# A change to a kernel

A Trainium2 kernel in Tile for eight cores. Each change is traced through the code before it is run; then its result is given, and at the end why.

## The inputs

From the reference program:

~~~python
D_MODEL = 1024
BATCH = 1
SEQ = 512
DEPTH = 2
N_META = 16
BLOCK = 128
WINDOW = 128
ATT_HEADS = 8
ATT_KV_HEADS = 2
HEAD_DIM = 64
SSM_HEADS = 16
SSM_HEAD_DIM = 64
SSM_INNER = SSM_HEADS * SSM_HEAD_DIM
SSM_GROUPS = 2
SSM_STATE = 64
SSM_CONV = 4
CONF_DIM = D_MODEL
CONF_KERNEL = 31
D_FF = 4 * D_MODEL
EPS = 1e-6
LN_EPS = 1e-5
Q_W = ATT_HEADS * HEAD_DIM
KV_W = ATT_KV_HEADS * HEAD_DIM
BC_W = SSM_GROUPS * SSM_STATE
XBC_W = SSM_INNER + 2 * BC_W
S_Q = Q_W
S_K = S_Q + KV_W
S_V = S_K + KV_W
S_Z = S_V + SSM_INNER
S_XBC = S_Z + XBC_W
IN_W = S_XBC + SSM_HEADS
MIX_W = Q_W + SSM_INNER
N_EVEN = (DEPTH + 1) // 2
N_ODD = DEPTH // 2
FRONT_PAD = BLOCK - N_META
kernel_name = "hybrid_swa_ssd_conformer_trunk"
~~~

The reference program's inputs, by name, type and shape, before any split over the cores:

~~~text
x: bfloat16 [1, 512, 1024]
meta_tokens: bfloat16 [16, 1024]
mix_norm_even: bfloat16 [1, 1024]
w_in: bfloat16 [1, 1024, 3088]
ssm_conv_w: bfloat16 [1, 4, 1280]
ssm_conv_b: bfloat16 [1, 1280]
dt_bias: bfloat16 [1, 16]
a_log: bfloat16 [1, 16]
d_skip: bfloat16 [1, 16]
ssm_norm_w: bfloat16 [1, 1024]
q_norm: bfloat16 [1, 64]
k_norm: bfloat16 [1, 64]
sinks: bfloat16 [1, 8]
w_out: bfloat16 [1, 1536, 1024]
mix_norm_odd: bfloat16 [1, 1024]
pw1_w: bfloat16 [1, 1024, 2048]
pw1_b: bfloat16 [1, 2048]
dw_w: bfloat16 [1, 31, 1024]
dw_b: bfloat16 [1, 1024]
ln_g: bfloat16 [1, 1024]
ln_b: bfloat16 [1, 1024]
pw2_w: bfloat16 [1, 1024, 1024]
pw2_b: bfloat16 [1, 1024]
mlp_norm: bfloat16 [2, 1024]
w_up: bfloat16 [2, 1024, 4096]
w_down: bfloat16 [2, 4096, 1024]
~~~

## The kernel

This version passes the check below. Parts that the changes do not touch are left out, as marked.

~~~python
import numpy as np
import ml_dtypes
import concourse.bass as bass
from concourse import mybir
BF = mybir.dt.bfloat16
F32 = mybir.dt.float32
AF = mybir.ActivationFunctionType
OP = mybir.AluOpType
AX = mybir.AxisListType
EPS = 1e-6
LN_EPS = 1e-5
NEG = -1e30
# ... lines 13 to 33 left out
C_ID, C_TRI, C_SEL, C_DIST = 0, 128, 256, 512
# ... lines 35 to 66 left out
R_CWX, R_CWB, R_CBX, R_CBB, R_SN, R_QK, R_GO, R_GM = 0, 4, 8, 9, 10, 11, 12, 13
R_BA, R_BG, R_DWB, R_LNG, R_LNB, R_P2B, R_DW = 15, 16, 17, 18, 19, 20, 21
# ... lines 69 to 71 left out
def kernel(tc, ins, outs):
    nc = tc.nc
    out = outs[0]
    V, S, T, P, D = nc.vector, nc.scalar, nc.tensor, nc.gpsimd, nc.sync
# ... lines 76 to 84 left out
    with ExitStack() as es:
        W = es.enter_context(tc.sbuf_pool(name="wts", bufs=1))
        K = es.enter_context(tc.sbuf_pool(name="keep", bufs=1))
        X = es.enter_context(tc.sbuf_pool(name="tmp", bufs=2))
        RX = es.enter_context(tc.sbuf_pool(name="rx", bufs=3))
        PM = es.enter_context(tc.psum_pool(name="pm", bufs=3))
        PY = es.enter_context(tc.psum_pool(name="py", bufs=1))
        PA = es.enter_context(tc.psum_pool(name="pa", bufs=2))
        PS = es.enter_context(tc.psum_pool(name="ps", bufs=2))
        def dbg(name, ap, shape, dt):
            if DBG:
                t = nc.dram_tensor("dbg_" + name, list(shape), dt)
                nc.sync.dma_start(out=t[tuple(slice(None) for _ in shape)], in_=ap)
# ... lines 98 to 104 stand in the diff
        S.dma_start(out=xt[64:80, :], in_=ins["meta_tokens"][:, :])
        ct = W.tile([128, C_END], BF, name="ct")
        S.dma_start(out=ct[:, 0:256], in_=ctab[:, 0:256])
        gT = K.tile([128, 8], BF, name="gT")
        S.dma_start(out=gT[:], in_=ins["mix_norm_even"][0].rearrange("(k p) -> p k", p=128))
        dw_in = K.tile([31, 128], BF, name="dw_in")
        S.dma_start(out=dw_in[:], in_=ins["dw_w"][0])
        ident = ct[:, C_ID:C_ID + 128]
        tri = ct[:, C_TRI:C_TRI + 128]
# ... lines 114 to 120 left out
        sel2 = W.tile([16, 2, 128], F32, name="sel2")
# ... lines 122 to 127 left out
        S.add_instruction(mybir.InstLoadActFuncSet(act_func_set_id=6, name=nc.get_next_instruction_name(), engine=S.engine))
        def power(o, i, scale, p, bias=None):
# ... lines 130 to 133 left out
        def warm(n, behind=None, cols=512):
            wps = PA.tile([128, 512], F32, name="at", tag="at")
# ... lines 136 to 140 left out
        def beat(f):
            def g(*a, **k):
                m = f(*a, **k)
                beats.append(m)
                return m
            return g
# ... lines 147 to 151 left out
        win = W.tile([128, 8, 578], BF, name="win", tag="win")
# ... lines 153 to 157 left out
        def load_win(idx, gate=None):
            for o, src, w in [offs[i] for i in idx]:
                d = D.dma_start(out=win[:, :, o:o + w], in_=wi[:, :, bass.ds(src, w)])
                if gate is not None:
# ... lines 162 to 168 stand in the diff
        V.tensor_scalar(ssx[:, 2:3], ssx[:, 1:2], 1.0 / 1024, EPS, OP.mult, OP.add)
        power(ssx[:, 3:4], ssx[:, 0:1], 1.0 / 1024, -0.5, bias=ssx[:, 2:3])
        dgx = K.tile([80, 2, 80], BF, name="dgx")
        V.tensor_scalar(dgx[:, 0, :], ident[0:80, 0:80], ssx[:, 3:4], None, OP.mult)
        V.scalar_tensor_tensor(dgx[:, 1, :], ident[0:80, 0:80], ssx[:, 3:4], dgx[:, 0, :], OP.mult, OP.subtract)
# ... lines 174 to 178 left out
        uT = [K.tile([128, 8, 272], BF, name="uTA", tag="partA"), K.tile([128, 8, 256], BF, name="uTB", tag="partB")]
# ... lines 180 to 182 left out
        for i in range(2):
            for j in range(2):
                v_up = V.tensor_tensor(fl[i][:, 4 * j:4 * j + 4, :], up[j][:, :, 32 * i:32 * i + 32], gain_k(j, 32), OP.mult)
        for j in range(2):
            V.tensor_tensor(uT[0][:, 4 * j:4 * j + 4, 0:16], up[j][:, :, 64:80], gain_k(j, 16), OP.mult)
        turn = []
# ... lines 189 to 256 left out
        wup = [W.tile([128, 8, 512], BF, name="wup0"), None]
# ... lines 258 to 261 left out
        def load_mlp(L, i):
            for j in range(4):
                L.append(D.dma_start(out=wup[i][:, 2 * j:2 * j + 2, :], in_=ins["w_up"][i, j * 256:j * 256 + 256, :].rearrange("(k p) f -> p k f", p=128)))
            for j in range(4):
                L.append(D.dma_start(out=wdn[i][:, j:j + 1, :], in_=ins["w_down"][i, j * 128:j * 128 + 128, :].rearrange("(m p) f -> p m f", p=128)))
        def late_loads():
# ... lines 268 to 286 left out
        def paced(L, depth, gate=None):
            for i, d in enumerate(L):
                if i >= depth:
                    after(d, L[i - depth], sync=True)
                elif gate is not None:
                    after(d, gate, sync=True)
# ... lines 293 to 299 left out
        pc = K.tile([128, 24], F32, name="pc")
        after(V.tensor_copy(pc[:, 0:15], pp[:, 0:15]), v_up)
        def col(r):
            return pc[:, r:r + 1]
        V.tensor_scalar(pc[0:64, R_QK:R_QK + 1], pc[0:64, R_QK:R_QK + 1], 0.125, None, OP.mult)
        cdx = K.tile([128, 9, 128], BF, name="cdx")
        for i in (4, 5, 6, 7, 0, 1, 2, 3):
            cdx_last = V.tensor_scalar(cdx[:, i, :], ident, col(R_CWX + i), None, OP.mult)
        after(V.tensor_copy(spf[:, 4:5], sp[:, 4:5]), v_up)
# ... lines 309 to 314 stand in the diff
                V.tensor_copy(bias[:, o + 16:o + 17], sp[:, 4:5])
            sk = K.tile([32, 1], F32, name="sk")
            V.tensor_tensor(sk[:], spf[0:32, 4:5], ident[0:32, 16:17], OP.mult)
            V.tensor_scalar(bias[0:32, D_TM:D_TM + 272], bias[0:32, D_TM:D_TM + 272], sk[:], None, OP.add)
        pc2 = K.tile([128, 6], F32, name="pc2")
        dwd = K.tile([128, 31, 128], BF, name="dwd")
        gl = K.tile([128, 30 + 528], BF, name="gl")
        V.memset(gl[:, 0:30], 0.0)
        def conv_taps():
            pw = PS.tile([128, 64], BF, name="pp", tag="sd")
# ... lines 325 to 333 left out
        xraw = K.tile([128, 3 + 528], BF, name="xraw")
        braw = K.tile([128, 3 + 528], BF, name="braw")
# ... lines 336 to 344 left out
        def residual():
            hp = PM.tile([128, 528], BF, name="hp", tag="mm")
            T.transpose(hp[:, 0:16], xm[:], ident[0:16, 0:16])
            for b in range(4):
                T.transpose(hp[:, 16 + b * 128:144 + b * 128], xr[:, b, :], ident)
            for h in H:
                h.h = X.tile([128, h.nt], F32, name=f"h0{h.s}", tag="hx" + h.s)
                S.copy(h.h[:], hp[:, h.t0:h.t0 + h.nt])
        def sigmoid_of(e, o):
            S.activation(o, e, AF.Exp, scale=-1.0)
# ... lines 355 to 367 stand in the diff
            nt, u = h.nt, uT[h.i]
            ps = PM.tile([128, 272], F32, name="mm", tag="mm")
            for k in range(8):
                m = T.matmul(ps[:, 0:nt], lhsT=win[:, k, o:o + 128], rhs=u[:, k, :], start=k == 0, stop=k == 7)
            return ps[:, 0:nt]
        def stage_qk(h):
            nt, u, s = h.nt, uT[h.i], h.s
            nb = len(h.blk)
# ... lines 376 to 385 stand in the diff
            if h.i == 0:
                V.tensor_copy(kM[:, 0:16], kT[:, 0:16])
                h.kT_op = kT_op
        def stage_vdt(h):
            nt, u, s = h.nt, uT[h.i], h.s
            nb = len(h.blk)
            h.dt = K.tile([128, 3, 2], F32, name="dt" + s)
            h.ahl = K.tile([128, 3, 4], BF, name="ahl" + s)
            if h.i == 0:
                V.memset(h.dt[:, 0, :], 0.0)
            pvt = PM.tile([128, 512], F32, name="mm", tag="mm")
            pv = pvt[:, 0:66 * nb].rearrange("p (b f) -> p b f", b=nb)
            for c, (o, L) in enumerate(h.blk):
                for k in range(8):
                    T.matmul(pv[0:L, c, :], lhsT=u[:, k, o:o + L], rhs=win[:, k, 512:578], start=k == 0, stop=k == 7)
            if h.i == 0:
                S.copy(vt[0:16, 0, 0:64], pv[0:16, 0, 0:64])
# ... lines 403 to 413 stand in the diff
            V.tensor_copy(h.ahl[:, 0:nb, 0:2], ad)
            h.dt_op = V.tensor_tensor(h.ahl[:, 0:nb, 2:4], ad, h.ahl[:, 0:nb, 0:2], OP.subtract)
        def stage_bc(h):
# ... lines 417 to 448 stand in the diff
            nm = K.tile([128, 3], BF, name="nm" + s)
            for c, (o, L) in enumerate(h.blk):
                b = h.b0 + c
                q = h.qT[:, o:o + L]
                kc = kT[:, h.t0 + o:h.t0 + o + L]
# ... lines 454 to 460 left out
                sc = PA.tile([128, 512], F32, name="at", tag="at")
                T.matmul(sc[0:L, 0:n], lhsT=ident[0:L, 0:L], rhs=bias[0:L, bo:bo + n], start=True, stop=True)
                f = 0
                for kk, m in pieces:
# ... lines 465 to 470 stand in the diff
            else:
                T.matmul(sm[0:17, 0:nt].rearrange("p (c f) -> p c f", c=2), lhsT=ident[0:17, 0:17],
                         rhs=bias[0:17, D_TM + 144:D_TM + 272].unsqueeze(1).to_broadcast([17, 2, 128]), start=True, stop=True)
            T.matmul(sm[0:17, 0:nt], lhsT=kM[:], rhs=h.qT[:, 0:nt], start=False, stop=True, skip_group_check=True)
# ... lines 475 to 481 left out
            sT = PA.tile([128, 512], F32, name="at", tag="at")
            if h.i == 0:
                T.matmul(sT[:, 0:384], lhsT=ident, rhs=bias[:, D_TC - 128:D_TC + 256], start=True, stop=True)
            else:
                T.matmul(sT[:, 0:512].rearrange("p (c f) -> p c f", c=2), lhsT=ident,
                         rhs=bias[:, D_TC:D_TC + 256].unsqueeze(1).to_broadcast([128, 2, 256]), start=True, stop=True)
            for i, (c, o, p) in enumerate(slots):
# ... lines 489 to 494 stand in the diff
                beat(T.matmul)(sm[0:17, o:o + L], lhsT=nm[0:L, c:c + 1].to_broadcast([L, 17]), rhs=ident[0:L, 0:L],
                         start=False, stop=True, skip_group_check=True)
                if npc:
                    T.matmul(sT[:, f:f + 128 * npc].rearrange("p (c f) -> p c f", c=npc), lhsT=nm[:, c:c + 1].to_broadcast([128, 128]),
                             rhs=ident.unsqueeze(1).to_broadcast([128, npc, 128]), start=False, stop=True, skip_group_check=True)
                    f += 128 * npc
            pT = X.tile([128, 512], BF, name="pT", tag="pT")
# ... lines 502 to 507 stand in the diff
                beat(T.matmul)(ov[:, o:o + 128], lhsT=vt[:, h.b0 + c - p, :], rhs=pT[:, i * 128:i * 128 + 128],
                         start=False, stop=True, skip_group_check=True)
# ... lines 510 to 515 stand in the diff
            ag(s, h.rxa[:], h.att[:, 0:nt])
            dbg("att" + s, h.att[:, 0:nt], [64, nt], BF)
            dbg("q" + s, h.qT[:, 0:nt], [64, nt], BF)
        def stage_decay(h):
# ... lines 520 to 549 stand in the diff
            T.matmul(y[:, 0:nt], lhsT=cdx[:, 8, :], rhs=h.xs[:, 0:nt], start=True, stop=True)
            groups = [[0], [1, 2]] if h.i == 0 else [[0, 1]]
            for g in groups:
                nc_ = len(g)
                L = h.blk[g[0]][1]
                o0 = h.blk[g[0]][0]
# ... lines 556 to 602 stand in the diff
                    if not (h.i == 1 and i == nc_ - 1):
# ... lines 604 to 609 stand in the diff
            S.mul(h.mx[:, 0:nt], yz[:, 0:nt], col(R_SN))
# ... lines 611 to 622 stand in the diff
                    after(m, behind)
                pay = K.tile([1, n], BF, name="py" + nm)
                S.copy(pay[:], ps[0:1, 0:n])
                return pay[:]
            rx = K.tile([8, n], BF, name="ry" + nm)
            return rx, make
        def row_power(rx, n, lhsT, scale, p, tag):
            ps = PA.tile([128, 512], F32, name="at", tag="at")
# ... lines 631 to 634 left out
        def send_h(h, pay, nm, behind=None):
            n = pay.shape[1]
            h.rx = RX.tile([128, 8, n], BF, name="rh" + nm, tag="rx" + h.s)
            h.rq, make = ssq_rows(h.h[:], n, nm, behind)
            ag(h.s, h.rx[:], pay[:], rows=(h.rq[:], make))
        def stage_wout(h):
            nt = h.nt
            pa = PM.tile([128, 272], F32, name="mm", tag="mm")[:, 0:nt]
# ... lines 643 to 649 stand in the diff
                for r in range(4):
                    T.matmul(ps[g], lhsT=wos[:, 4 * g + r, :], rhs=h.rxs[:, 4 * g + r, :], start=r == 0, stop=r == 3)
            h.wout = rb, ps
        def stage_fin(h, nm, gain, behind=None):
            nt = h.nt
            rb, ps = h.wout
            V.tensor_tensor(rb[0][:, 0:nt], rb[0][:, 0:nt], ps[0], OP.mult)
            V.tensor_tensor(h.h[:], h.h[:], rb[0][:, 0:nt], OP.add)
            hg = X.tile([128, 272], F32, name="hg", tag="hg")[:, 0:nt]
            V.tensor_scalar(hg, h.h[:], gain, None, OP.mult)
            V.tensor_tensor(rb[1][:, 0:nt], rb[1][:, 0:nt], ps[1], OP.mult)
            pay = K.tile([128, nt], BF, name="ph" + nm)
            V.scalar_tensor_tensor(pay[:], rb[1][:, 0:nt], gain, hg, OP.mult, OP.add)
            V.tensor_tensor(h.h[:], h.h[:], rb[1][:, 0:nt], OP.add)
            dbg("h1" + h.s, h.h[:], [128, h.nt], F32)
            send_h(h, pay, nm, behind)
# ... lines 666 to 674 stand in the diff
                for k in range(8):
                    mu = T.matmul(ps, lhsT=wup[layer][:, k, m * 128:(m + 1) * 128], rhs=h.rx[:, k, :], start=k == 0, stop=k == 7)
                    h.up_last = mu
                    if k == 0 and m == ms[0] and behind is not None:
                        after(mu, behind)
                rl = X.tile([128, 272], F32, name="rl", tag="rl")
                if m % 2 == 0:
                    S.activation(rl[:, 0:n], ps, AF.Relu)
                    S.activation(a[:, m, 0:n], rl[:, 0:n], AF.Square)
# ... lines 684 to 689 stand in the diff
            for d in range(8):
                ps = psum_mm(d)[:, 0:n]
                for m in range(4):
                    T.matmul(ps, lhsT=wdn[layer][:, m, d * 128:(d + 1) * 128], rhs=a[:, m, 0:n], start=m == 0, stop=m == 3)
                if d % 2 == 0:
# ... lines 695 to 700 stand in the diff
        def stage_res(h, n, nm, gain, nm2):
            red, rbs = h.red, h.rbs
            hg = X.tile([128, 272], F32, name="hg", tag="hg")[:, 0:n]
            S.mul(hg, h.h[:], gain)
            t = X.tile([128, 272], F32, name="t", tag="t")
            ps = psum_mm(0)[:, 0:n]
            for r in range(8):
                h.red_last = T.matmul(ps, lhsT=ident, rhs=red[:, r, :], start=r == 0, stop=r == 7)
            V.tensor_tensor(t[:, 0:n], ps, rbs[:, 0:n], OP.mult)
            pay = K.tile([128, n], BF, name="ph" + nm2)
            h.pay_op = V.scalar_tensor_tensor(pay[:], t[:, 0:n], gain, hg, OP.mult, OP.add)
            hn = X.tile([128, n], F32, name="hm" + nm, tag="hx" + h.s)
            V.tensor_tensor(hn[:], h.h[:], t[:, 0:n], OP.add)
            h.h = hn
            send_h(h, pay, nm2)
        B2 = [(0, 128), (128, 128)]
        def col2(r):
            return pc2[:, r - R_BA:r - R_BA + 1]
        def conf_params():
            pp2 = PS.tile([128, 64], BF, name="pp2", tag="sd")
            T.transpose(pp2[:, 0:6], prm2[:], ident[0:6, 0:6])
            V.tensor_copy(pc2[:, 0:6], pp2[:, 0:6])
# ... lines 723 to 753 stand in the diff
            pay = K.tile([2, 256], F32, name="pl" + h.s)
            rx = K.tile([16, 256], F32, name="rl" + h.s)
# ... lines 756 to 781 stand in the diff
            ag(h.s, h.rxc[:], sv[:], "R p f -> S p R f")
        def stage_conf2(h, nm, gain):
            o = 16 if h.i == 0 else 0
            h0 = h.h[:, o:o + 256]
            hg = X.tile([128, 272], F32, name="hg", tag="hg")[:, 0:256]
            V.tensor_scalar(hg, h0, col2(R_P2B), gain, OP.add, OP.mult)
            ps = PM.tile([128, 272], F32, name="mm", tag="mm")[:, 0:256]
# ... lines 789 to 796 left out
            send_h(h, pay, nm)
        def stage_turn(h):
            hl = K.tile([128, 2, 256], BF, name="hl" + h.s)
            V.tensor_copy(hl[:, 0, :], h.h[:])
            V.tensor_tensor(hl[:, 1, :], h.h[:], hl[:, 0, :], OP.subtract)
# ... lines 802 to 807 stand in the diff
                T.matmul(ps[:, 256 + b:257 + b], lhsT=h.rq[:, b * 128:b * 128 + 128], rhs=ones[0:8, 0:1], start=True, stop=True)
            V.tensor_copy(hT[:], ps[:, 0:256].rearrange("p (b d) -> p b d", b=2))
            power(rc[:], ps[:, 256:258], 1.0 / 1024, -1.0)
        def stage_last(h):
            h.last = []
            reds = RX.tile([128, 2, 8, 128], BF, name="rd" + h.s, tag="rx" + h.s)
            for b in range(2):
                part = K.tile([128, 8, 128], BF, name=f"pt{b}{h.s}", tag=f"pt{b}")
                for c in range(2):
                    ps = psum_mm(2 * b + c)
# ... lines 818 to 826 stand in the diff
                ps = PA.tile([128, 512], F32, name="at", tag="at")
                for r in range(8):
                    h.red_last = T.matmul(ps[:, 0:128], lhsT=ident, rhs=red[:, r, :], start=r == 0, stop=r == 7)
                fo = K.tile([128, 128], BF, name=f"fo{b}{h.s}")
                V.scalar_tensor_tensor(fo[:], ps[:, 0:128], rc[:, b:b + 1], hT[:, b, :], OP.mult, OP.add)
                ro = ros[:, b]
# ... lines 833 to 899 stand in the diff
~~~

## The check

Each version is built for the chip and then run in the instruction-level simulator with its race detector on. The run must end, and the outputs must be finite and agree with the reference within bounds. A version can fail by a data race, a semaphore race, a deadlock, NaN or inf, wrong values, a read of memory that it has not written, or a refusal by the build. The simulator fills memory that was never written with NaN and refuses most reads of bytes that still belong to an earlier tile. Tile gives a tile its slot at its first write; tiles of one tag take their slots in the order in which the code first writes them, while other ready work may be reordered; a deadlock over slots is found when the kernel is built.

## Change 1, to the kernel above

~~~diff
--- before.py
+++ after.py
@@ -98,7 +98,7 @@
         def after(later, earlier, sync=False):
             cls = mybir.DependencyClass.Sync if sync else mybir.DependencyClass.NoSync
             tc.add_manual_dep(later.ins, earlier.ins.name, mybir.DependencyInfo(cls, mybir.DependencyReason.DATA), reason="order")
-        xt = K.tile([80, 1024], BF, name="xt")
+        xt = K.tile([80, 1024], BF, name="xt", tag="EB")
         x2 = ins["x"][0]
         D.dma_start(out=xt[0:32, :], in_=x2[bass.ds(pid_s * 32, 32), :])
         x_load = D.dma_start(out=xt[32:64, :], in_=x2[bass.ds(pid_s * 32 + 256, 32), :])
@@ -162,7 +162,7 @@
                     after(d, gate, sync=True)
             return d
         load_win((4, 5, 6, 7))
-        junk = K.tile([80, 1024], BF, name="junk")
+        junk = K.tile([80, 1024], BF, name="junk", tag="EA")
         ssx = K.tile([80, 4], F32, name="ssx")
         S.activation(junk[:, 0:560], xt[:, 0:560], AF.Square, accum_out=ssx[:, 0:1])
         V.scalar_tensor_tensor(junk[:, 560:], xt[:, 560:], 1.0, xt[:, 560:], OP.mult, OP.mult, accum_out=ssx[:, 1:2])
@@ -309,6 +309,8 @@
         after(V.tensor_tensor(cdx[:, 8, :].rearrange("p (h d) -> p h d", h=2), ident.rearrange("p (h d) -> p h d", h=2),
                               sp[:, 5:7].unsqueeze(2).to_broadcast([128, 2, 64]), OP.mult), v_up)
         bias = K.tile([128, D_END], BF, name="bias")
+        neg = K.tile([128, 128], BF, name="neg")
+        after(V.tensor_scalar(neg[:], tri, 1.0, -NEG, OP.subtract, OP.mult), v_up)
         def make_bias(kT_op):
             after(V.tensor_scalar(bias[:], ct[:, C_DIST:C_END], tb[:, 0:1], None, OP.mult), kT_op)
             for o in (D_M1, D_M2, D_M0):
@@ -355,13 +357,18 @@
             S.activation(o, o, AF.Ln, bias=1.0)
             return S.activation(o, o, AF.Exp, scale=-1.0)
         def silu_from(ps, outs_, n, fbias, nm):
-            c = X.tile([128, 272], F32, name="c" + nm, tag="gg")[:, 0:n]
-            e = X.tile([128, 272], F32, name="e" + nm, tag="th")[:, 0:n]
+            c = X.tile([128, 272], F32, name="c" + nm, tag="sc", bufs=4)[:, 0:n]
+            e = X.tile([128, 272], F32, name="e" + nm, tag="se", bufs=4)[:, 0:n]
             if fbias is None:
                 V.tensor_scalar(c, ps, -43.0, None, OP.max)
             else:
                 V.tensor_scalar(c, ps, fbias, -43.0, OP.add, OP.max)
-            sigmoid_of(c, e)
+            yield
+            S.activation(e, c, AF.Exp, scale=-1.0)
+            yield
+            S.activation(e, e, AF.Ln, bias=1.0)
+            yield
+            S.activation(e, e, AF.Exp, scale=-1.0)
             for o, (p0, p1_) in outs_:
                 V.tensor_tensor(o, c[p0:p1_], e[p0:p1_], OP.mult)
         def proj(h, o):
@@ -376,10 +383,12 @@
             ps = proj(h, 384)
             sq = X.tile([128, 272], BF, name="sq", tag="sq")
             S.activation(sq[:, 0:nt], ps, AF.Square)
+            yield
             ms = PA.tile([128, 512], F32, name="at", tag="at")[:, 0:nt]
             beat(T.matmul)(ms, lhsT=blk64, rhs=sq[:, 0:nt], start=True, stop=True)
             rq = X.tile([128, 272], F32, name="rq", tag="rq")
             power(rq[:, 0:nt], ms, 1.0, -0.5)
+            yield
             h.qT = K.tile([64, 272], BF, name="qT" + s)
             V.scalar_tensor_tensor(h.qT[:, 0:nt], ps[0:64], pc[0:64, R_QK:R_QK + 1], rq[0:64, 0:nt], OP.mult, OP.mult)
             kT_op = V.scalar_tensor_tensor(kT[:, h.t0:h.t0 + nt], ps[64:128], pc[64:128, R_QK:R_QK + 1], rq[64:128, 0:nt], OP.mult, OP.mult)
@@ -403,11 +412,13 @@
                 V.tensor_tensor(h.dt[0:16, 0, :], pv[0:16, 0, 64:66], spf[0:16, 0:2], OP.add)
             S.copy(vt[:, h.b0 + nb - 2:h.b0 + nb, 0:64], pv[:, nb - 2:nb, 0:64])
             V.tensor_tensor(h.dt[:, nb - 2:nb, :], pv[:, nb - 2:nb, 64:66], spf[:, 0:2].unsqueeze(1).to_broadcast([128, 2, 2]), OP.add)
+            yield
             d = h.dt[:, 0:nb, :]
             e1 = X.tile([128, 3, 2], F32, name="e1", tag="e1")[:, 0:nb, :]
             S.activation(e1, d, AF.Abs)
             S.activation(e1, e1, AF.Exp, scale=-1.0)
             S.activation(e1, e1, AF.Ln, bias=1.0)
+            yield
             V.scalar_tensor_tensor(d, d, 0.0, e1, OP.max, OP.add)
             ad = X.tile([128, 3, 2], F32, name="ad", tag="ad")[:, 0:nb, :]
             V.tensor_tensor(ad, d, na[:].unsqueeze(1).to_broadcast([128, nb, 2]), OP.mult)
@@ -417,32 +428,30 @@
             nt, u, s = h.nt, uT[h.i], h.s
             nb = len(h.blk)
             ps = proj(h, 256)
-            h.gate = S.copy(braw[:, 3 + h.t0:3 + h.t0 + nt], ps)
+            S.copy(braw[:, 3 + h.t0:3 + h.t0 + nt], ps)
         def stage_x(h):
             nt, u, s = h.nt, uT[h.i], h.s
             nb = len(h.blk)
             ps = proj(h, 128)
-            V.tensor_copy(xraw[:, 3 + h.t0:3 + h.t0 + nt], ps)
-        def stage_sconv(h):
-            nt, u, s = h.nt, uT[h.i], h.s
-            nb = len(h.blk)
-            h.Bt = K.tile([64, 272], BF, name="Bt" + s)
-            h.Ct = K.tile([64, 272], BF, name="Ct" + s)
-            h.xs = K.tile([128, 272], BF, name="xs" + s)
+            S.copy(xraw[:, 3 + h.t0:3 + h.t0 + nt], ps)
+        def stage_sconv(h, part):
+            nt, s = h.nt, h.s
+            if part == "b":
+                h.Bt = K.tile([64, 272], BF, name="Bt" + s)
+                h.Ct = K.tile([64, 272], BF, name="Ct" + s)
+                outs_, c0, raw, b = [(h.Bt[:, 0:nt], (0, 64)), (h.Ct[:, 0:nt], (64, 128))], 4, braw, R_CBB
+            else:
+                h.xs = K.tile([128, 272], BF, name="xs" + s)
+                outs_, c0, raw, b = [(h.xs[:, 0:nt], (0, 128))], 0, xraw, R_CBX
             ps = PM.tile([128, 272], F32, name="mm", tag="mm")[:, 0:nt]
             for k in range(4):
-                beat(T.matmul)(ps, lhsT=cdx[:, 4 + k, :], rhs=braw[:, h.t0 + k:h.t0 + k + nt], start=k == 0, stop=k == 3)
-            silu_from(ps, [(h.Bt[:, 0:nt], (0, 64)), (h.Ct[:, 0:nt], (64, 128))], nt, col(R_CBB), "b")
-            ps = PM.tile([128, 272], F32, name="mm", tag="mm")[:, 0:nt]
-            for k in range(4):
-                beat(T.matmul)(ps, lhsT=cdx[:, k, :], rhs=xraw[:, h.t0 + k:h.t0 + k + nt], start=k == 0, stop=k == 3)
-            silu_from(ps, [(h.xs[:, 0:nt], (0, 128))], nt, col(R_CBX), "x")
+                T.matmul(ps, lhsT=cdx[:, c0 + k, :], rhs=raw[:, h.t0 + k:h.t0 + k + nt], start=k == 0, stop=k == 3)
+            yield from silu_from(ps, outs_, nt, col(b), part + s)
         def stage_z(h):
-            nt, u, s = h.nt, uT[h.i], h.s
-            nb = len(h.blk)
+            nt, s = h.nt, h.s
             ps = proj(h, 0)
             h.sz = K.tile([128, 272], F32, name="sz" + s)
-            silu_from(ps, [(h.sz[:, 0:nt], (0, 128))], nt, None, "z")
+            yield from silu_from(ps, [(h.sz[:, 0:nt], (0, 128))], nt, None, "z" + s)
         def stage_att(h):
             s, nt = h.s, h.nt
             nb = len(h.blk)
@@ -465,6 +474,7 @@
                     beat(T.matmul)(sc[0:L, f:f + m], lhsT=q, rhs=kk, start=False, stop=True, skip_group_check=True)
                     f += m
                 V.tensor_reduce(nm[0:L, c:c + 1], sc[0:L, 0:n], AX.X, OP.max, negate=True)
+                yield
             sm = PA.tile([128, 512], F32, name="at", tag="at")
             if h.i == 0:
                 T.matmul(sm[0:17, 0:nt], lhsT=ident[0:17, 0:17], rhs=bias[0:17, D_TM:D_TM + 272], start=True, stop=True)
@@ -489,6 +499,7 @@
                 k0 = h.t0 + o - 128 * p
                 beat(T.matmul)(sT[:, i * 128:i * 128 + 128], lhsT=kT[:, k0:k0 + 128], rhs=h.qT[:, o:o + 128],
                          start=False, stop=True, skip_group_check=True)
+            yield
             f = 0
             for c, (o, L) in enumerate(h.blk):
                 npc = min(h.b0 + c, 2)
@@ -502,6 +513,7 @@
             pM = X.tile([32, 272], BF, name="pM", tag="pM")
             S.activation(pM[0:17, 0:nt], sm[0:17, 0:nt], AF.Exp)
             S.activation(pT[:, 0:128 * ns], sT[:, 0:128 * ns], AF.Exp)
+            yield
             ov = PA.tile([128, 512], F32, name="at", tag="at")
             T.matmul(ov[:, 0:nt], lhsT=vt[0:17, 0, :], rhs=pM[0:17, 0:nt], start=True, stop=True)
             for i, (c, o, p) in enumerate(slots):
@@ -510,6 +522,7 @@
             rr = X.tile([64, 272], F32, name="rr", tag="rr")
             S.activation(rr[:, 0:nt], ov[64:128, 0:nt], AF.Ln)
             S.activation(rr[:, 0:nt], rr[:, 0:nt], AF.Exp, scale=-1.0)
+            yield
             h.att = K.tile([64, 272], BF, name="att" + s)
             V.tensor_tensor(h.att[:, 0:nt], ov[0:64, 0:nt], rr[:, 0:nt], OP.mult)
             h.rxa = K.tile([64, 8, h.nt], BF, name="rxa" + s)
@@ -520,30 +533,40 @@
             cum = PS.tile([128, 512], F32, name="sd", tag="sd")
             s = h.s
             h.decay = {}
+            todo = []
             for g in [[0], [1, 2]] if h.i == 0 else [[0, 1]]:
                 nc_ = len(g)
                 L = h.blk[g[0]][1]
                 c0 = g[0]
-                bc = PA.tile([128, 512], F32, name="at", tag="at")[:, 0:nc_ * 2 * L].rearrange("p (c h l) -> p c h l", c=nc_, h=2)
+                if L == 16:
+                    bct = cum[:, 64:96]
+                else:
+                    bct = PA.tile([128, 512], F32, name="at", tag="at")[:, 0:512]
+                bc = bct.rearrange("p (c h l) -> p c h l", c=nc_, h=2)
+                cbp = cum[:, 8 * len(h.decay):]
+                for lo in range(2):
+                    T.matmul(cbp[0:L, 0:2 * nc_].rearrange("p (c h) -> p c h", c=nc_), lhsT=tri[0:L, 0:L],
+                             rhs=h.ahl[0:L, c0:c0 + nc_, 2 * lo:2 * lo + 2], start=lo == 0, stop=lo == 1)
                 for i in range(nc_):
                     for hd in range(2):
                         for lo in range(2):
                             T.matmul(bc[:, i, hd, :], lhsT=h.ahl[0:L, c0 + i, 2 * lo + hd:2 * lo + hd + 1].to_broadcast([L, 128]),
                                      rhs=tri[0:L, 0:L], start=lo == 0, stop=lo == 1)
-                cbp = cum[:, 8 * len(h.decay):]
-                for lo in range(2):
-                    T.matmul(cbp[0:L, 0:2 * nc_].rearrange("p (c h) -> p c h", c=nc_), lhsT=tri[0:L, 0:L],
-                             rhs=h.ahl[0:L, c0:c0 + nc_, 2 * lo:2 * lo + 2], start=lo == 0, stop=lo == 1)
-                nac = X.tile([128, 4], F32, name="nac", tag="nac")
+                nac = X.tile([128, 4], F32, name="nac", tag=f"nac{L}")
                 V.tensor_scalar(nac[0:L, 0:2 * nc_], cbp[0:L, 0:2 * nc_], -1.0, None, OP.mult)
-                E = (K if h.i else X).tile([128, 2, 2, 128], F32, name="E" + s, tag="E" + s)[:, 0:nc_, :, 0:L]
+                E = K.tile([128, nc_, 2, L], F32, name=f"E{L}" + s, tag=("E16" if L == 16 else "EA" if h.i == 0 else "EB"))
+                Ec = K.tile([64, nc_, 2, L], F32, name=f"Ec{L}" + s)
+                h.decay[c0] = (E, Ec)
+                S.activation(Ec, bc[0:64], AF.Exp)
+                todo.append((L, nc_, bc, nac, E))
+            yield
+            for L, nc_, bc, nac, E in todo:
+                for i in range(nc_):
+                    T.matmul(bc[0:L, i], lhsT=ident[0:L, 0:L], rhs=neg[0:L, 0:L].unsqueeze(1).to_broadcast([L, 2, L]),
+                             start=False, stop=True, skip_group_check=True)
                 for i in range(nc_):
                     for hd in range(2):
-                        V.tensor_scalar(E[0:L, i, hd, :], bc[0:L, i, hd, :], nac[0:L, 2 * i + hd:2 * i + hd + 1], 0.0, OP.add, OP.min)
-                S.activation(E[0:L], E[0:L], AF.Exp)
-                Ec = (K if h.i else X).tile([64, 2, 2, 128], F32, name="Ec" + s, tag="Ec" + s)[:, 0:nc_, :, 0:L]
-                S.activation(Ec, bc[0:64], AF.Exp)
-                h.decay[c0] = (E, Ec)
+                        S.activation(E[0:L, i, hd, :], bc[0:L, i, hd, :], AF.Exp, bias=nac[0:L, 2 * i + hd:2 * i + hd + 1])
         def stage_ssd(h):
             s, nt = h.s, h.nt
             y = PY.tile([128, 512], F32, name="y", tag="y")
@@ -556,47 +579,47 @@
                 c0 = g[0]
                 first = h.i == 0 and c0 == 0
                 E, Ec = h.decay[c0]
+                tp = PS.tile([128, 2, 256], BF, name="sd", tag="sd")
+                for i in range(nc_):
+                    o = o0 + i * L
+                    T.transpose(tp[0:L, i, 128:192], h.Bt[:, o:o + L], ident[0:64, 0:64])
+                    T.transpose(tp[0:L, i, 0:128], h.xs[:, o:o + L], ident)
                 cbp = PS.tile([128, 512], F32, name="sd", tag="sd")
                 for i in range(nc_):
                     o = o0 + i * L
-                    beat(T.matmul)(cbp[0:L, i * 128:i * 128 + L], lhsT=h.Bt[:, o:o + L], rhs=h.Ct[:, o:o + L], start=True, stop=True)
-                cbm = X.tile([128, 2, 128], F32, name="cbm", tag="cbm")[:, 0:nc_, 0:L]
-                V.tensor_tensor(cbm[0:L], cbp[0:L, 0:256].rearrange("p (c l) -> p c l", c=2)[:, 0:nc_, 0:L],
-                                tri[0:L, 0:L].unsqueeze(1).to_broadcast([L, nc_, L]), OP.mult)
-                Wt = X.tile([128, 2, 2, 128], BF, name="Wt", tag="Wt")[:, 0:nc_, :, 0:L]
-                V.tensor_tensor(Wt[0:L], E[0:L], cbm[0:L].unsqueeze(2).to_broadcast([L, nc_, 2, L]), OP.mult)
-                tp = PS.tile([128, 2, 256], BF, name="sd", tag="sd")
-                for i in range(nc_):
-                    o = o0 + i * L
-                    T.transpose(tp[0:L, i, 0:128], h.xs[:, o:o + L], ident)
-                    beat(T.transpose)(tp[0:L, i, 128:192], h.Bt[:, o:o + L], ident[0:64, 0:64])
-                xdt = X.tile([128, 2, 2, 64], BF, name="xdt", tag="xdt")[:, 0:nc_]
+                    T.matmul(cbp[0:L, i * 128:i * 128 + L], lhsT=h.Bt[:, o:o + L], rhs=h.Ct[:, o:o + L], start=True, stop=True)
+                xdt = K.tile([128, nc_, 2, 64], BF, name=f"xdt{L}" + s)
                 dtb = h.dt[0:L, c0:c0 + nc_, :].unsqueeze(3).to_broadcast([L, nc_, 2, 64])
                 V.tensor_tensor(xdt[0:L], tp[0:L, 0:nc_, 0:128].rearrange("p c (h d) -> p c h d", h=2), dtb, OP.mult)
-                Bk = X.tile([128, 2, 64], BF, name="Bk", tag="Bk")[:, 0:nc_]
+                Bk = K.tile([128, nc_, 64], BF, name=f"Bk{L}" + s)
                 S.copy(Bk[0:L], tp[0:L, 0:nc_, 128:192])
-                xw = X.tile([128, 2, 2, 64], BF, name="xw", tag="xw")[:, 0:nc_]
+                xw = K.tile([128, nc_, 2, 64], BF, name=f"xw{L}" + s)
                 V.tensor_tensor(xw[0:L], xdt[0:L], E[0:L, :, :, L - 1:L].to_broadcast([L, nc_, 2, 64]), OP.mult)
+                Wt = K.tile([128, nc_, 2, L], BF, name=f"Wt{L}" + s)
+                V.tensor_tensor(Wt[0:L], E[0:L], cbp[0:L, 0:256].rearrange("p (c l) -> p c l", c=2)[:, 0:nc_, 0:L].unsqueeze(2).to_broadcast([L, nc_, 2, L]), OP.mult)
+                yield
                 if not first:
-                    CE = X.tile([64, 2, 2, 128], BF, name="CE", tag="CE")[:, 0:nc_, :, 0:L]
+                    CE = K.tile([64, nc_, 2, L], BF, name="CE" + s)
                     V.tensor_tensor(CE, Ec, h.Ct[:, o0:o0 + nc_ * L].rearrange("p (c l) -> p c l", c=nc_).unsqueeze(2).to_broadcast([64, nc_, 2, L]), OP.mult)
+                yield
                 sp_ = PS.tile([128, 512], F32, name="sd", tag="sd")
                 for i in range(nc_):
-                    beat(T.matmul)(sp_[0:64, i * 128:i * 128 + 128], lhsT=Bk[0:L, i, :], rhs=xw[0:L, i].rearrange("p h d -> p (h d)"), start=True, stop=True)
+                    T.matmul(sp_[0:64, i * 128:i * 128 + 128], lhsT=Bk[0:L, i, :], rhs=xw[0:L, i].rearrange("p h d -> p (h d)"), start=True, stop=True)
                 for i in range(nc_):
                     o = o0 + i * L
                     for hd in range(2):
                         pr = slice(hd * 64, hd * 64 + 64)
-                        beat(T.matmul)(y[pr, o:o + L], lhsT=xdt[0:L, i, hd, :], rhs=Wt[0:L, i, hd, :], start=False, stop=True, skip_group_check=True)
+                        T.matmul(y[pr, o:o + L], lhsT=xdt[0:L, i, hd, :], rhs=Wt[0:L, i, hd, :], start=False, stop=True, skip_group_check=True)
+                yield
                 for i in range(nc_):
                     o = o0 + i * L
                     if not first:
                         for hd in range(2):
                             pr = slice(hd * 64, hd * 64 + 64)
-                            beat(T.matmul)(y[pr, o:o + L], lhsT=self_sb[0][:, pr], rhs=CE[:, i, hd, :], start=False, stop=True, skip_group_check=True)
+                            T.matmul(y[pr, o:o + L], lhsT=self_sb[0][:, pr], rhs=CE[:, i, hd, :], start=False, stop=True, skip_group_check=True)
                     if first:
                         V.tensor_copy(st[:], sp_[0:64, 0:128])
-                    else:
+                    elif not (h.i == 1 and i == nc_ - 1):
                         for hd in range(2):
                             pr = slice(hd * 64, hd * 64 + 64)
                             V.scalar_tensor_tensor(st[:, pr], st[:, pr], Ec[:, i, hd, L - 1:L], sp_[0:64, i * 128 + hd * 64:i * 128 + hd * 64 + 64], OP.mult, OP.add)
@@ -604,6 +627,7 @@
                         sb = X.tile([64, 128], BF, name="sb", tag="sb")
                         V.tensor_copy(sb[:], st[:])
                         self_sb[0] = sb
+                    yield
             yz = K.tile([128, 272], F32, name="yz" + s)
             V.tensor_tensor(yz[:, 0:nt], y[:, 0:nt], h.sz[:, 0:nt], OP.mult)
             h.mx = K.tile([128, 272], BF, name="mx" + s)
@@ -611,12 +635,13 @@
             h.rxs = RX.tile([128, 8, nt], BF, name="rxs" + s, tag="rx" + s)
             h.ry, make = ssq_rows(yz[:, 0:nt], nt, "y" + s)
             ag(s, h.rxs[:], h.mx[:, 0:nt], rows=(h.ry[:], make))
-            dbg("ssm" + s, h.mx[:, 0:nt], [128, nt], BF)
         self_sb = [None]
         def ssq_rows(src, n, nm, behind=None):
+            mid = mids.pop(nm, "")
             def make():
                 sq = X.tile([128, 272], BF, name="sq", tag="sq")
                 S.activation(sq[:, 0:n], src, AF.Square)
+                go(mid)
                 ps = PS.tile([128, 512], F32, name="sd", tag="sd") if nm[0] == "y" else PA.tile([128, 512], F32, name="at", tag="at")
                 m = T.matmul(ps[0:1, 0:n], lhsT=ones[:, 0:1], rhs=sq[:, 0:n], start=True, stop=True)
                 if behind is not None:
@@ -643,7 +668,9 @@
             for r in range(8):
                 T.matmul(pa, lhsT=woa[:, r, :], rhs=h.rxa[:, r, :], start=r == 0, stop=r == 7)
             V.tensor_tensor(h.h[:], h.h[:], pa, OP.add)
+            yield
             rb = [row_power(h.ry, nt, ct[0:8, C_SEL + 128 * g:C_SEL + 128 * g + 128], 1.0 / 512, -0.5, f"rb{g}") for g in range(2)]
+            yield
             ps = []
             for g in range(2):
                 ps.append(PM.tile([128, 272], F32, name="mm", tag="mm")[:, 0:nt])
@@ -666,9 +693,9 @@
         def psum_mm(i):
             pool, tag = ((PM, "mm"), (PS, "sd"), (PY, "y"), (PM, "mm"), (PS, "sd"))[i % 5]
             return pool.tile([128, 512], F32, name=tag, tag=tag)
-        def stage_up(h, layer, n, ms=range(4), behind=None):
-            if ms[0] == 0:
-                h.a = X.tile([128, 4, 272], BF, name="a", tag="a")
+        def stage_up(h, layer, n, behind=None):
+            ms = range(4)
+            h.a = X.tile([128, 4, 272], BF, name="a", tag="a")
             a = h.a
             for m in ms:
                 ps = psum_mm(m)[:, 0:n]
@@ -684,6 +711,7 @@
                 else:
                     V.tensor_scalar(rl[:, 0:n], ps, 0.0, None, OP.max)
                     V.tensor_tensor(a[:, m, 0:n], rl[:, 0:n], rl[:, 0:n], OP.mult)
+                yield
         def stage_down(h, layer, n, nm):
             a = h.a
             part = K.tile([128, 8, n], BF, name="part" + nm, tag="part" + h.s)
@@ -695,6 +723,8 @@
                     S.copy(part[:, d, :], ps)
                 else:
                     V.tensor_copy(part[:, d, :], ps)
+                if d < 7:
+                    yield
             h.rbs = row_power(h.rq, n, ones[0:8, :], 1.0 / 1024, -1.0, "rb0")
             h.red = RX.tile([128, 8, n], BF, name="red" + nm, tag="rx" + h.s)
             ag(h.s, h.red[:], part[:], "R p S f -> S p R f", "rearrange")
@@ -723,31 +753,36 @@
         def stage_conf1(h):
             n = h.nt
             rbs = row_power(h.rq, n, ones[0:8, :], 1.0 / 1024, -0.5, "rb0")
+            yield
             pg = PM.tile([128, 272], F32, name="mm", tag="mm")[:, 0:n]
             for k in range(8):
                 m = T.matmul(pg, lhsT=wp1[:, k, 128:256], rhs=h.rx[:, k, :], start=k == 0, stop=k == 7)
                 if k == 0:
                     h.conf_first = m
+            gg = X.tile([128, 272], F32, name="gg", tag="gg")[:, 0:n]
+            V.tensor_tensor(gg, pg, rbs[:, 0:n], OP.mult)
+            V.tensor_scalar(gg, gg, col2(R_BG), -43.0, OP.add, OP.max)
+            yield
             pa = PM.tile([128, 272], F32, name="mm", tag="mm")[:, 0:n]
             for k in range(8):
                 T.matmul(pa, lhsT=wp1[:, k, 0:128], rhs=h.rx[:, k, :], start=k == 0, stop=k == 7)
-            gg = X.tile([128, 272], F32, name="gg", tag="gg")[:, 0:n]
-            th = X.tile([128, 272], F32, name="eg", tag="th")[:, 0:n]
-            V.tensor_tensor(gg, pg, rbs[:, 0:n], OP.mult)
-            V.tensor_scalar(gg, gg, col2(R_BG), -43.0, OP.add, OP.max)
-            sigmoid_of(gg, th)
             aa = X.tile([128, 272], F32, name="aa", tag="aa")[:, 0:n]
             V.tensor_tensor(aa, pa, rbs[:, 0:n], OP.mult)
-            h.gl_op = V.scalar_tensor_tensor(gl[:, 30 + h.t0:30 + h.t0 + n], aa, col2(R_BA), th, OP.add, OP.mult)
+            th = X.tile([128, 272], F32, name="eg", tag="th")[:, 0:n]
+            sigmoid_of(gg, th)
+            V.scalar_tensor_tensor(gl[:, 30 + h.t0:30 + h.t0 + n], aa, col2(R_BA), th, OP.add, OP.mult)
         def stage_conv(h):
             ps = PM.tile([128, 272], F32, name="mm", tag="mm")[:, 0:256]
             t1 = (16, 272)[h.i]
             for k in range(31):
                 T.matmul(ps, lhsT=dwd[:, k, :], rhs=gl[:, t1 + k:t1 + k + 256], start=k == 0, stop=k == 30)
+                if k in (10, 20):
+                    yield
             h.c = K.tile([128, 256], BF, name="c" + h.s)
             V.tensor_scalar(h.c[:], ps, col2(R_DWB), None, OP.add)
             sq = X.tile([128, 272], BF, name="sq", tag="sq")
             S.activation(sq[:, 0:256], ps, AF.Square, bias=col2(R_DWB))
+            yield
             pst = PS.tile([128, 512], F32, name="sd", tag="sd")
             T.matmul(pst[0:2, 0:256], lhsT=e01[:, 0, :], rhs=h.c[:], start=True, stop=False)
             T.matmul(pst[0:2, 0:256], lhsT=e01[:, 1, :], rhs=sq[:, 0:256], start=False, stop=True)
@@ -756,26 +791,26 @@
             S.copy(pay[:], pst[0:2, 0:256])
             ag(h.s, rx[:], pay[:], "R p f -> S (R p) f")
             h.rxl = rx
-        def stage_ln(h, behind=None):
+        def stage_ln(h):
             rx = h.rxl
             pm = PA.tile([128, 512], F32, name="at", tag="at")
-            m = T.matmul(pm[:, 0:256], lhsT=sel2[:, 0, :], rhs=rx[:], start=True, stop=True)
+            T.matmul(pm[:, 0:256], lhsT=sel2[:, 0, :], rhs=rx[:], start=True, stop=True)
             T.matmul(pm[:, 256:512], lhsT=sel2[:, 1, :], rhs=rx[:], start=True, stop=True)
-            if behind is not None:
-                after(m, behind.pw2_last)
+            yield
             m2 = X.tile([128, 272], F32, name="rb1", tag="rb1")[:, 0:256]
             S.activation(m2, pm[:, 0:256], AF.Square)
             t = X.tile([128, 272], F32, name="gg", tag="gg")[:, 0:256]
-            d = V.tensor_tensor(t, h.c[:], pm[:, 0:256], OP.subtract)
-            if behind is not None:
-                after(d, behind.pay_op)
             V.tensor_tensor(m2, pm[:, 256:512], m2, OP.subtract)
             V.tensor_scalar(m2, m2, 0.0, None, OP.max)
+            V.tensor_tensor(t, h.c[:], pm[:, 0:256], OP.subtract)
             power(m2, m2, 1.0, -0.5, bias=ec[:, 2:3])
+            yield
             th = X.tile([128, 272], F32, name="el", tag="th")[:, 0:256]
             V.scalar_tensor_tensor(t, t, col2(R_LNG), m2, OP.mult, OP.mult)
             V.tensor_scalar(t, t, col2(R_LNB), -43.0, OP.add, OP.max)
+            yield
             sigmoid_of(t, th)
+            yield
             sv = K.tile([128, 256], BF, name="sv" + h.s)
             V.tensor_tensor(sv[:], t, th, OP.mult)
             h.rxc = RX.tile([128, 8, 256], BF, name="rxc" + h.s, tag="rx" + h.s)
@@ -802,6 +837,7 @@
             h.hT = hT = K.tile([128, 2, 128], F32, name="hT" + h.s)
             h.rc = rc = K.tile([128, 2], F32, name="rc" + h.s)
             ps = PA.tile([128, 512], F32, name="at", tag="at")
+            yield
             for b in range(2):
                 for lo in range(2):
                     T.matmul(ps[:, b * 128:b * 128 + 128], lhsT=hl[:, lo, b * 128:b * 128 + 128], rhs=ident, start=lo == 0, stop=lo == 1)
@@ -818,9 +854,12 @@
                     for m in range(4):
                         T.matmul(ps[:], lhsT=h.a[:, m, b * 128:b * 128 + 128], rhs=wdn[1][:, m, c * 512:c * 512 + 512], start=m == 0, stop=m == 3)
                     (S.copy if c == 0 else V.tensor_copy)(part[:, 4 * c:4 * c + 4, :], ps[:].rearrange("p (r d) -> p r d", r=4))
+                    if c == 0:
+                        yield
                 red = reds[:, b]
                 ag(h.s + "ab"[b], red, part[:], "R p S f -> S p R f", "rearrange")
                 h.last.append((b, red, h.hT, h.rc))
+                yield
         def stage_out(h):
             ros = RX.tile([128, 2, 8, 128], BF, name="ro" + h.s, tag="rx" + h.s)
             for b, red, hT, rc in h.last:
@@ -833,67 +872,50 @@
                 ag(h.s + "cd"[b], ro, fo[:], "R p j -> S p R j")
                 t0 = h.i * 256 + b * 128
                 D.dma_start(out=out[0, t0:t0 + 128, :], in_=ro.rearrange("p r j -> p (r j)"))
-        def mixer(h):
-            stage_att(h)
-            stage_ssd(h)
-        def res0(h):
-            stage_res(h, h.nt, "1" + h.s, col(R_GO), "2" + h.s)
-        def pw2(h):
-            stage_conf2(h, "3" + h.s, pc[:, R_GM + 1:R_GM + 2])
+                yield
         A, B = H
-        stage_qk(A)
-        stage_vdt(A)
-        stage_bc(A)
-        stage_x(A)
-        make_bias(A.dt_op)
-        stage_qk(B)
-        stage_vdt(B)
-        L = late_loads()
-        paced(L, 3)
-        stage_decay(A)
-        stage_att(A)
-        stage_sconv(A)
-        stage_bc(B)
-        stage_x(B)
-        stage_decay(B)
-        stage_z(A)
-        stage_ssd(A)
-        stage_sconv(B)
-        stage_z(B)
-        residual()
-        wup[1] = W.tile([128, 8, 512], BF, name="wup1", tag="win")
-        L2 = []
-        load_mlp(L2, 1)
-        paced(L[-1:] + L2, 1)
-        stage_att(B)
-        stage_wout(A)
-        stage_ssd(B)
-        conf_params()
-        stage_wout(B)
-        stage_fin(A, "1A", col(R_GM))
-        stage_up(A, 0, A.nt, (0, 1))
-        stage_fin(B, "1B", col(R_GM), A.up_last)
-        stage_up(A, 0, A.nt, (2, 3))
-        stage_down(A, 0, A.nt, "1A")
-        stage_up(B, 0, B.nt, (0, 1))
-        res0(A)
-        stage_up(B, 0, B.nt, (2, 3), A.red_last)
-        stage_down(B, 0, B.nt, "1B")
-        stage_conf1(A)
-        res0(B)
-        stage_conv(A)
-        stage_conf1(B)
-        stage_ln(A)
-        stage_conv(B)
-        pw2(A)
-        stage_ln(B, A)
-        stage_turn(A)
-        stage_up(A, 1, 256)
-        pw2(B)
-        stage_last(A)
-        stage_turn(B)
-        stage_up(B, 1, 256, (0, 1))
-        stage_out(A)
-        stage_up(B, 1, 256, (2, 3), A.red_last)
-        stage_last(B)
-        stage_out(B)
+        def loads():
+            L = late_loads()
+            paced(L, 3)
+            wup[1] = None
+            h_loads.append(L)
+        def loads1():
+            wup[1] = W.tile([128, 8, 512], BF, name="wup1", tag="win")
+            L2 = []
+            load_mlp(L2, 1)
+            paced(h_loads[0][-1:] + L2, 1)
+        h_loads = []
+        mids = {}
+        made = {
+            "qk": stage_qk, "vdt": stage_vdt, "bc": stage_bc, "x": stage_x, "z": stage_z,
+            "b": lambda h: stage_sconv(h, "b"), "sx": lambda h: stage_sconv(h, "x"),
+            "dec": stage_decay, "att": stage_att, "ssd": stage_ssd, "wout": stage_wout,
+            "fin": lambda h: stage_fin(h, "1" + h.s, col(R_GM)),
+            "up0": lambda h: stage_up(h, 0, h.nt), "dn0": lambda h: stage_down(h, 0, h.nt, "1" + h.s),
+            "res": lambda h: stage_res(h, h.nt, "1" + h.s, col(R_GO), "2" + h.s),
+            "conf": stage_conf1, "conv": stage_conv, "ln": stage_ln,
+            "pw": lambda h: stage_conf2(h, "3" + h.s, pc[:, R_GM + 1:R_GM + 2]),
+            "turn": stage_turn, "up1": lambda h: stage_up(h, 1, 256), "last": stage_last, "out": stage_out,
+            "bias": lambda h: make_bias(h.dt_op), "load": lambda h: loads(), "load1": lambda h: loads1(),
+            "resid": lambda h: residual(), "par": lambda h: conf_params(),
+        }
+        live = {}
+        def go(script):
+            for w in script.split():
+                w, _, n = w.partition("*")
+                for _ in range(int(n or 1)):
+                    if w not in live:
+                        live[w] = made[w[:-1]]({"A": A, "B": B}[w[-1]]) or iter(())
+                    next(live[w], None)
+        PE, ACT, DVE = mybir.EngineType.PE, mybir.EngineType.Activation, mybir.EngineType.DVE
+        with tc.manual_schedule(engines={PE, ACT, DVE}):
+            go("qkA bcA qkA xA bA qkA bA qkB sxA bA sxA bA vdtA sxA vdtA bA sxA vdtA biasA")
+            go("decA bcB attA qkB xB decA attA qkB loadA")
+            go("zA attA vdtB zA attA zA zA ssdA bB ssdA vdtB ssdA sxB attA bB ssdA sxB vdtB attA bB sxB decB bB sxB attA decB bB")
+            go("ssdA sxB ssdA ssdA zB attB ssdA zB attB zB ssdA zB ssdA residA load1A attB ssdB")
+            go("ssdB attB woutA ssdB attB ssdB attB ssdB parA")
+            go("woutA ssdB woutA finA")
+            go("woutB woutB up0A up0A woutB finB up0A up0A")
+            go("dn0A*8 up0B up0B resA up0B up0B dn0B*3 confA dn0B*5")
+            go("confA confA confA resB convA convA convA confB convA confB confB lnA confB lnA lnA lnA lnA convB*4")
+            go("pwA lnB lnB turnA up1A turnA up1A lnB up1A lnB up1A lnB lastA*2 pwB turnB lastA*2 turnB up1B*2 outA*2 up1B*2 lastB*4 outB*2")
~~~

### Trace

1. Hunks in order.
 - `xt` gets tag "EB" and `junk` gets tag "EA" in K (bufs=1).
 - New constant `neg` [128,128] BF.
 - `silu_from` becomes a generator, with tags "sc" and "se" at four buffers.
 - `stage_qk`, `stage_vdt` and `stage_att` gain yields.
 - `stage_sconv` is split into "b" and "x".
 - `stage_decay` is rewritten: `bc` may live in `cum`, a mask matmul goes onto `bc`, and `E` comes straight from the Scalar engine.
 - `stage_ssd` uses K tiles, reads `cbp` directly and skips B's last state update.
 - `ssq_rows` gains a `go(mid)` call; `stage_up`, `stage_down`, conformer and last stages gain yields or are reordered.
 - The call list becomes `go(...)` scripts under `manual_schedule`.

2. Tags "EA" and "EB". `xt` is 1024 × 2 = 2048 bytes per partition. `E` for B is `[128, 2, 2, 128]` F32, 2 × 2 × 128 × 4 = 2048 bytes, the same. `junk` and A's 128-row `E` match too; the 16-row `E` has its own tag "E16". `E` for B is first written in the second `decB`, long after the input transposes. The printed readers of `xt` and `junk` are the two sum-of-squares operations; other readers may be in left-out lines. Nothing printed shows a late reader.

3. `neg`. `V.tensor_scalar(neg[:], tri, 1.0, -NEG, OP.subtract, OP.mult)` gives (tri − 1) × 1e30: 0 where tri is 1, −1e30 where it is 0. It is written before any stage runs. bf16 holds 1e30, and identity times it gives finite sums. The operand is legal and initialised.

4. `silu_from`. Two calls can overlap; "sc" and "se" hold four each, and every `ps` is read by the first Vector operation before the first yield. PM releases are therefore early. That closes the question of a PM hold here.

5. PA slots (two) around `decA bcB attA qkB xB decA`. The first `decA` holds one slot for the 128-row `bc` across its yield. `attA` takes the other for `sc`, freed by its reduce. `qkB`, on its second call, takes that freed slot for `ms`, freed by `power`. Then `decA` finishes. At most two are live, and slots come from the free pool, so no cycle appears.

6. Removed lines: `h.gate`, `h.gl_op` and the `behind` arguments of `stage_ln`. Whether a left-out line uses `h.gate` is not shown. `mids` is empty, so `mids.pop(nm, "")` yields "" and `go("")` does nothing.

7. `stage_decay`, written bits. B: `groups` is [[0, 1]], nc_ = 2, L = 128, and `bc` is a whole PA bank of 512 fp32 columns. The matmuls run `for i`, `for hd`, `for lo` with `start=lo == 0`:
 - (0,0): start on columns 0:128, then an add.
 - (0,1): start on 128:256, then an add.
 - (1,0): start on 256:384, then an add.
 - (1,1): start on 384:512, then an add.
 The Trainium skill's PSUM page says a first matmul clears the bits of the whole 2 KiB bank in the quadrants it writes, leaving the data. Each output covers 128 partitions, so all four quadrants. After (1,1) only columns 384:512 have bits set. The sums themselves are intact, so `S.activation(Ec, bc[0:64], AF.Exp)` reads right values.

8. Does the later mask add? `T.matmul(bc[0:L, i], lhsT=ident..., rhs=neg..., start=False, stop=True, skip_group_check=True)`. For i = 0 it writes 0:256, where bits are clear, so by the same page it overwrites: the cumulative sums are replaced by 0 or −1e30. For i = 1, 256:384 is overwritten and only 384:512 accumulates. The flag `skip_group_check` silences a check and restores no bits.

9. A, first group, L = 16: `bct = cum[:, 64:96]`. hd = 1's start clears the bits of columns 64:80. Then the second group's `cbp[0:L, ...]` at column 8 starts in the same `cum` bank over 128 partitions and clears 80:96 as well. Both heads of the 16-row mask overwrite. A's second group repeats step 7.

10. Could another matmul set those bits before the mask? The bank stays the tile's own between the yields, and nothing else writes it. Elsewhere the kernel seeds a bank with one start over all columns later accumulated: `sm`, `sT`, `ov` and `y` each do. `bc` is the one with several starts followed by an accumulate onto the earlier pieces.

11. Consequence. `S.activation(E[...], bc[...], AF.Exp, bias=nac...)` computes exp(0 + nac) on the kept triangle, with `nac` the negated cumulative sum. It should be exp(cum_l − cum_s), at most 1. `ad` is dt times `na`; with a decaying state it is negative, so `nac` is positive and grows over up to 128 steps. The old code clamped with `0.0, OP.add, OP.min`; no clamp remains. An exponent above about 88 overflows fp32, and `yz` squared in `ssq_rows` overflows at about half of that. The ranges of dt and `na` stand in left-out lines. An average step of 0.35 to 0.7 already reaches those limits; smaller steps leave finite wrong values.

12. `stage_ssd`: `V.tensor_tensor(Wt[0:L], E[0:L], cbp...)` has one PSUM input, which is legal. `tp` and `cbp` fit two PS slots, with `cum` long released. `CE` uses `self_sb[0]`, set by A's earlier trip. B's skipped final state is not read later. Nothing further fails here.

13. `load1A` first writes `wup1` in tag "win". The last user of `win` is `zB`, whose projection comes at its first call, earlier in that script line. This closes.

14. Weighing: the overwrite in steps 8 and 9 happens on every schedule, and no access race or slot cycle was found before it. The decay matrix loses its negative part and becomes a growing exponential. The likelier end is overflow to infinity on the way; a finite mismatch is the close alternative if the decays are small.

Verdict before the run: it produces NaN or inf (chance of passing: 13 in 100).

### Result

The version produced NaN or inf.

~~~text
concourse.bass_interp.WorkerFailure: Worker process crashed during simulation: 1 (exit code 1), 2 (exit code 1), 5 (exit code 1), 6 (exit code 1), 7 (exit code 1), 8 (exit code 1)
Worker 1 raised bass_rust.NonfiniteError: dt.float32@at_468_set+256:[[512, 128], [1, 128]]_acted has 120 nonfinite elements, 0.732421875%
(The other workers' errors are in this exception's `raised`, and on stderr.)
~~~

## Trying a fix

Steps 7, 8 and 11 found this. Worker 1's `at_468` is `bc`; `+256` with 128 columns is `bc[:, 1, 0, :]`, where bits were clear. The message's 120 is 15·16/2: kept entries of the last 15 rows, whose `nac` overflows. Each mask needs its sums added after its own start.

~~~diff
--- before.py
+++ after.py
@@ -559,10 +559,13 @@
                 h.decay[c0] = (E, Ec)
                 S.activation(Ec, bc[0:64], AF.Exp)
-                todo.append((L, nc_, bc, nac, E))
-            yield
-            for L, nc_, bc, nac, E in todo:
+                todo.append((L, nc_, c0, bc, nac, E))
+            yield
+            for L, nc_, c0, bc, nac, E in todo:
                 for i in range(nc_):
-                    T.matmul(bc[0:L, i], lhsT=ident[0:L, 0:L], rhs=neg[0:L, 0:L].unsqueeze(1).to_broadcast([L, 2, L]),
-                             start=False, stop=True, skip_group_check=True)
+                    for hd in range(2):
+                        T.matmul(bc[0:L, i, hd, :], lhsT=ident[0:L, 0:L], rhs=neg[0:L, 0:L], start=True, stop=False)
+                        for lo in range(2):
+                            T.matmul(bc[0:L, i, hd, :], lhsT=h.ahl[0:L, c0 + i, 2 * lo + hd:2 * lo + hd + 1].to_broadcast([L, L]),
+                                     rhs=tri[0:L, 0:L], start=False, stop=lo == 1)
                 for i in range(nc_):
                     for hd in range(2):
~~~

Each head's block now starts with the mask and adds both halves of the sums at once, so no other start clears its bits in between, in the 16-row block inside `cum` either. Kept entries become cum_l − cum_s and masked ones stay near −1e30. `Ec` has read the plain sums by then. No tile or slot is added. The risk is a second fault behind this crash, such as a late reader of `xt` or wrong values after the reordering. Chance of passing: 77 in 100.

The patched version passed the check.

The run confirms that the decay values come out right once each head's block has its own start and its sums after it; the patched version was not run on a chip. The patch cures the fault. The second phase now issues six matmuls per `i` where the change had one. The words "whose `nac` overflows" are loose: `nac` stays finite, and it is exp(`nac`) that overflows in those 120 entries. "Each mask needs its sums added after its own start" is too strong: one start per bank and quadrant in the first phase, with the later pieces written by `start=False`, would also keep the bits.

## Why change 1 failed

The rule is the one that the Trainium skill gives on its page "PSUM — Partial Sum Buffer": a matmul with `start` clears the written bits of its whole bank in the quadrants it writes, not the data, and one without it overwrites where a bit is clear.

The same starts on `bc` stood in the passing kernel, where nothing accumulated onto `bc` afterwards and `OP.add, OP.min` clamped at 0.

On a chip (not run) the measured rule on that page overwrites the same columns without an error, so the decay values would be wrong there too; this is not only a checker's objection.

The trace in hindsight. The forecast was right, by the true cause. Steps 7 and 8 decided it, with step 9 giving the 16-row case, which the patch also covers.

Step 11 is false where it gives "exp(0 + nac)" for all of `E`: block `(1, 1)`, columns 384:512, keeps its sum, as step 8 found. Step 12 is false in "`CE` uses `self_sb[0]`": `CE` is built from `Ec` and `h.Ct`; the two meet only in the matmul into `y`. Step 2 is false in calling the two sum-of-squares operations readers of `junk`: they read `xt` and only write `junk`.

Step 14's choice of infinity over finite wrong values rested on ranges of dt and `na` that step 11 notes as left out; the result settles that `nac` passed about 88. Steps 2 and 6 rested on left-out lines; the patched version keeps both the tags and the removals, and it passed. No second fault showed.

To carry over. When a change adds a `start=False` matmul over a PSUM bank that earlier matmuls filled in pieces, count the starts in that bank and quadrant: every start after the first clears the bits of the pieces already written, so the new matmul overwrites them.
